# A change to a kernel

A Trainium2 kernel in Tile for eight cores. Each change is traced through the code before it is run; then its result is given, and at the end why.

## The inputs

From the reference program:

~~~python
D_MODEL = 1024
BATCH = 1
SEQ = 1024
DEPTH = 1
CHUNK = 64
LEFT_CHUNKS = 8
BAND = (LEFT_CHUNKS + 1) * CHUNK
ATT_HEADS = 8
ATT_HEAD_DIM = 64
ATT_WIDTH = ATT_HEADS * ATT_HEAD_DIM
MAX_REL = 128
LRU_WIDTH = D_MODEL
LRU_BLOCKS = 16
LRU_BLOCK = LRU_WIDTH // LRU_BLOCKS
CONV_WIDTH = 4
LRU_C = 8.0
D_FF = 2816
N_SUB = 3
EPS = 1e-6
PROJ_SIZES = (ATT_WIDTH, ATT_WIDTH, ATT_WIDTH, LRU_WIDTH, LRU_WIDTH, D_MODEL, D_MODEL)
PROJ_WIDTH = sum(PROJ_SIZES)
kernel_name = "hybrid_chunked_attn_rglru_macaron_block"
_drawn_inputs = setup_float32
def setup_float32(seed: int = 0) -> dict:
    key = jax.random.key(0)
    ks = jax.random.split(key, 24)
    L, D, F, W = DEPTH, D_MODEL, D_FF, LRU_WIDTH
    nrm = lambda k, shape, fan_in: jax.random.normal(k, shape, jnp.float32) * (fan_in ** -0.5)
    u = jax.random.uniform(ks[20], (L, W), jnp.float32, 0.9, 0.999)
    p = u ** (1.0 / LRU_C)
    lam = jnp.log(p) - jnp.log1p(-p)
    return {
        "x": jax.random.normal(ks[0], (BATCH, SEQ, D), jnp.float32),
        "c": jax.random.normal(ks[1], (BATCH, D), jnp.float32),
        "w_ada": nrm(ks[2], (L, D, N_SUB * 3 * D), D) * 0.5,
        "b_ada": 0.02 * jax.random.normal(ks[3], (L, N_SUB * 3 * D), jnp.float32),
        "norm_pre": 1.0 + 0.05 * jax.random.normal(ks[4], (L, N_SUB, D), jnp.float32),
        "norm_post": 1.0 + 0.05 * jax.random.normal(ks[5], (L, N_SUB, D), jnp.float32),
        "ffn1_w_gu": nrm(ks[6], (L, D, 2 * F), D),
        "ffn1_w_down": nrm(ks[7], (L, F, D), F),
        "w_in": nrm(ks[8], (L, D, PROJ_WIDTH), D),
        "rel_bias": 0.5 * jax.random.normal(ks[9], (L, ATT_HEADS, 2 * MAX_REL + 1), jnp.float32),
        "conv_w": nrm(ks[10], (L, CONV_WIDTH, W), CONV_WIDTH),
        "conv_b": 0.02 * jax.random.normal(ks[11], (L, W), jnp.float32),
        "lru_wa": nrm(ks[12], (L, LRU_BLOCKS, LRU_BLOCK, LRU_BLOCK), LRU_BLOCK),
        "lru_ba": 0.02 * jax.random.normal(ks[13], (L, W), jnp.float32),
        "lru_wx": nrm(ks[14], (L, LRU_BLOCKS, LRU_BLOCK, LRU_BLOCK), LRU_BLOCK),
        "lru_bx": 0.02 * jax.random.normal(ks[15], (L, W), jnp.float32),
        "lru_lambda": lam,
        "w_att_o": nrm(ks[16], (L, ATT_WIDTH, D), ATT_WIDTH),
        "w_rec_o": nrm(ks[17], (L, W, D), W),
        "w_out": nrm(ks[18], (L, D, D), D),
        "ffn2_w_gu": nrm(ks[19], (L, D, 2 * F), D),
        "ffn2_w_down": nrm(ks[21], (L, F, D), F),
    }
def setup_float32(seed=0):
    import zlib
    import numpy as np
    out = dict(_drawn_inputs(seed))
    spreads = {}
    factors = {'norm_post': 3.156, 'rel_bias': 3.193, 'conv_b': 3.043, 'lru_ba': 26.935, 'lru_bx': 8.0}
    for name, (base, spread) in spreads.items():
        noise = np.random.default_rng([zlib.crc32(name.encode()), seed]).standard_normal(out[name].shape)
        drawn = base * np.exp(spread * noise) if base else spread * noise
        out[name] = __import__('jax').numpy.asarray(drawn.astype(out[name].dtype))
    for name, factor in factors.items():
        out[name] = (out[name] * factor).astype(out[name].dtype)
    return out
def setup_inputs():
    return {k: jnp.asarray(v).astype(jnp.bfloat16) for k, v in setup_float32(0).items()}
~~~

## The kernel

This version passes the check below.

~~~python
import concourse.bass as bass
from concourse import mybir
from concourse.kernels.custom_comms.operand import DstId, get_peer_info, remote_transfer
from concourse.libnrt import PhysicalAddress, logical_to_physical_core_id
BF = mybir.dt.bfloat16
F32 = mybir.dt.float32
ACTF = mybir.ActivationFunctionType
ALU = mybir.AluOpType
AX = mybir.AxisListType
EIGHT = ("core_a", "core_b", "hbm")
D = 1024
DFF = 2816
FL = DFF // 8
EPS = 1e-6
NEG = -1.0e30
def input_shard_spec():
    return {
        "x": (None, EIGHT, None),
        "c": (None, EIGHT),
        "w_ada": (None, EIGHT, None),
        "rel_bias": (None, EIGHT, None),
        "conv_w": (None, None, EIGHT),
        "conv_b": (None, EIGHT),
        "lru_wa": (None, EIGHT, None, None),
        "lru_ba": (None, EIGHT),
        "lru_wx": (None, EIGHT, None, None),
        "lru_bx": (None, EIGHT),
        "lru_lambda": (None, EIGHT),
    }
def kernel(tc, ins, outs):
    nc = tc.nc
    out = outs[0]
    GROUP = [list(range(8))]
    pid = nc.sync.partition_id()
    from contextlib import ExitStack
    with ExitStack() as es:
        P = lambda name, bufs=1, **k: es.enter_context(tc.sbuf_pool(name=name, bufs=bufs, **k))
        dst = P("dst")
        cst = P("cst")
        wts = P("wts")
        reg = P("reg")
        work = P("work", 2)
        psum = es.enter_context(tc.psum_pool(name="mm", bufs=4))
        psum2 = es.enter_context(tc.psum_pool(name="mm2", bufs=2))
        es.enter_context(tc.manual_schedule(engines={mybir.EngineType.PE}))
        hta = dst.tile([128, 8, 8, 128], BF, name="hta")
        htb = dst.tile([128, 8, 8, 128], BF, name="htb")
        ract = dst.tile([128, 22, 128], BF, name="ract")
        rrec = dst.tile([128, 8, 128], BF, name="rrec")
        rg = dst.tile([128, 8, 256], BF, name="rg")
        ratt = dst.tile([128, 4, 128], BF, name="ratt")
        rmod0 = dst.tile([128, 8, 16], F32, name="rmod0")
        rmod1 = dst.tile([128, 8, 56], F32, name="rmod1")
        def after(dma, *insts):
            for i in insts:
                tc.add_manual_dep(dma.ins, i.ins.name, mybir.DependencyInfo(mybir.DependencyClass.Sync, mybir.DependencyReason.DATA),
                                  reason="load behind the exchange")
        def behind(inst, prev):
            tc.add_manual_dep(inst.ins, prev.ins.name, mybir.DependencyInfo(mybir.DependencyClass.NoSync, mybir.DependencyReason.DATA),
                              reason="issue order")
            return inst
        xb0 = cst.tile([128, 1024], BF, name="xb0")
        nc.sync.dma_start(out=xb0[:], in_=ins["x"][0])
        ccol = cst.tile([128, 1], BF, name="ccol")
        nc.sync.dma_start(out=ccol[:], in_=ins["c"][0].rearrange("(p o) -> p o", o=1))
        rb = cst.tile([1, 257], BF, name="rb")
        rflip = cst.tile([128, 2], BF, name="rflip")
        ada = wts.tile([128, 9216], BF, name="ada", tag="A")
        nc.sync.dma_start(out=ada[:, 0:2048], in_=ins["w_ada"][0][:, 0:2048])
        def load_gu(name):
            g = wts.tile([128, 8, FL], BF, name=name + "g", tag="wg")
            u = wts.tile([128, 8, FL], BF, name=name + "u", tag="wu")
            src = ins[name][0]
            d = nc.sync.dma_start(out=g[:], in_=src[:, bass.ds(pid * FL, FL)].rearrange("(k p) f -> p k f", p=128))
            second = lambda: nc.sync.dma_start(out=u[:], in_=src[:, bass.ds(pid * FL + DFF, FL)].rearrange("(k p) f -> p k f", p=128))
            return g, u, d, second
        wg1, wu1, _, load_u1 = load_gu("ffn1_w_gu")
        vrow = cst.tile([128, 128], BF, name="vrow")
        nc.sync.dma_start(out=vrow[0:72, :], in_=ins["b_ada"][0].rearrange("(j p) -> j p", p=128))
        nc.sync.dma_start(out=vrow[72:96, :], in_=ins["norm_pre"][0].rearrange("s (j p) -> (s j) p", p=128))
        nc.sync.dma_start(out=vrow[96:120, :], in_=ins["norm_post"][0].rearrange("s (j p) -> (s j) p", p=128))
        def load_down(name, *behind):
            t = reg.tile([128, 22, 1024], BF, name=name, offset=0)
            src = ins[name][0].rearrange("(R t q) d -> t R q d", t=22, q=16)
            for a in range(22):
                after(nc.sync.dma_start(out=t[:, a, :], in_=src[a]), *behind)
            return t
        vrow2 = cst.tile([8, 128], BF, name="vrow2")
        wina = wts.tile([128, 8, 384], BF, name="wina")
        winb = wts.tile([128, 8, 320], BF, name="winb")
        win = ins["w_in"][0]
        def load_win(dst_ap, base, n):
            d = nc.sync.dma_start(out=dst_ap, in_=win[:, bass.ds(pid * n + base, n)].rearrange("(k p) f -> p k f", p=128))
            after(d, lastac)
        def load_mixer():
            load_win(wina[:, :, 128:256], 1536, 128)
            load_win(wina[:, :, 0:64], 0, 64)
            load_win(wina[:, :, 64:128], 512, 64)
            load_win(wina[:, :, 256:384], 2560, 128)
            load_win(winb[:, :, 0:64], 1024, 64)
            load_win(winb[:, :, 64:192], 3584, 128)
            load_win(winb[:, :, 192:320], 4608, 128)
        ident = cst.tile([128, 128], BF, name="ident")
        anti = cst.tile([128, 128], BF, name="anti")
        halfi = cst.tile([128, 128], BF, name="halfi")
        ones = cst.tile([128, 128], BF, name="ones")
        nhalf = cst.tile([128, 1], F32, name="nhalf")
        warm = cst.tile([128, 1], F32, name="warm")
        nc.vector.memset(nhalf[:], -0.5)
        nc.scalar.activation(out=warm[:], in_=nhalf[:], func=ACTF.Silu)
        nc.vector.memset(ident[:], 0.0)
        nc.vector.memset(ones[:], 1.0)
        nc.vector.memset(anti[:], 0.0)
        nc.vector.memset(halfi[:], 0.0)
        for t, v, pat, base in ((ident, 1.0, -1, 0), (anti, 1.0, 1, -127), (halfi, 0.5, -1, 0)):
            nc.gpsimd.affine_select(out=t[:], in_=t[:], compare_op=ALU.not_equal, fill=v, base=base,
                                    pattern=[[pat, 128]], channel_multiplier=1)
        bh = cst.tile([128, 640], BF, name="bh")
        wab = cst.tile([128, 128], BF, name="wab")
        wxb = cst.tile([128, 128], BF, name="wxb")
        def load_small():
            nc.sync.dma_start(out=rflip[:], in_=ins["rel_bias"][0, 0, 0:256].rearrange("(a p) -> p a", p=128))
            nc.sync.dma_start(out=rb[:], in_=ins["rel_bias"][0])
            nc.sync.dma_start(out=vrow2[0:4, :], in_=ins["conv_w"][0])
            for i, n in enumerate(["conv_b", "lru_ba", "lru_bx", "lru_lambda"]):
                nc.sync.dma_start(out=vrow2[4 + i:5 + i, :], in_=ins[n][:, :])
            nc.gpsimd.memset(wab[:], 0.0)
            nc.gpsimd.memset(wxb[:], 0.0)
            for b in range(2):
                s = slice(64 * b, 64 * b + 64)
                nc.sync.dma_start(out=wab[s, s], in_=ins["lru_wa"][0, b])
                nc.sync.dma_start(out=wxb[s, s], in_=ins["lru_wx"][0, b])
        def position_bias():
            rrow = cst.tile([1, 768], BF, name="rrow")
            rr = nc.vector.tensor_copy(out=rrow[:, 0:512], in_=rb[:, 256:257].to_broadcast([1, 512]))
            behind(rr, last0[2])
            pfl = psum.tile([1, 256], F32, name="pfl", tag="mm")
            nc.tensor.matmul(pfl[:, 0:128], lhsT=rflip[:, 1:2], rhs=anti[:], start=True, stop=True)
            nc.tensor.matmul(pfl[:, 128:256], lhsT=rflip[:, 0:1], rhs=anti[:], start=True, stop=True)
            nc.vector.tensor_copy(out=rrow[:, 512:768], in_=pfl[:])
            rdram = nc.dram_tensor("rdram", [768], BF)
            nc.sync.dma_start(out=rdram[:].rearrange("(o n) -> o n", o=1), in_=rrow[:])
            hankel = bass.AP(tensor=rdram, offset=0, ap=[[1, 128], [1, 640]])
            nc.sync.dma_start(out=bh[:], in_=hankel)
        es.enter_context(tc.collective(
            replica_groups=GROUP,
            shared_outs=[hta[:], htb[:], ract[:], rrec[:], rg[:], ratt[:], rmod0[:], rmod1[:]],
            sems=28,
        ))
        cc = tc._current_collective
        semi = iter(cc.sems)
        def send(dst_ap, src_ap, acq, **kw):
            s = next(semi)
            inc = cc.remote_dma_broadcast_einops(dst_ap, src_ap, remote_sem=s, **kw)
            cc.wait_inc(s, inc, acquire=[acq])
        def rsqrt(ms):
            r = work.tile([128, 1], F32, name="rstd")
            nc.gpsimd.tensor_tensor(out=r[:], in0=ms, in1=nhalf[:], op=ALU.pow)
            return r
        PIECES = ((0, 1), (1, 3), (3, 6), (6, 8))
        def keep_warm(n):
            pw = psum2.tile([128, 512], F32, name="pw", tag="ps")
            for i in range(n):
                nc.tensor.matmul(pw[:], lhsT=ident[:], rhs=xb0[:, 0:512], start=True, stop=True)
        def transposes(srcs, scl, shf, hsrc, ht):
            last = []
            for n, (k0, k1) in enumerate(PIECES):
                pt = psum.tile([128, k1 - k0, 128], F32, name="ptn", tag="mm")
                for kk in range(k0, k1):
                    for i, (xs, dg) in enumerate(srcs):
                        nc.tensor.matmul(pt[:, kk - k0, :], lhsT=xs[:, kk * 128:(kk + 1) * 128], rhs=dg[:], start=(i == 0), stop=(i == len(srcs) - 1))
                if scl is None:
                    eng = nc.scalar.copy if n % 2 else nc.vector.tensor_copy
                    last.append(eng(out=hsrc[:, k0:k1, :], in_=pt[:]))
                else:
                    for kk in range(k0, k1):
                        o = hsrc[:, kk, :]
                        sc, sf = scl[:, kk:kk + 1], shf[:, kk:kk + 1]
                        if n % 2:
                            last.append(nc.scalar.activation(out=o, in_=pt[:, kk - k0, :], func=ACTF.Identity, scale=sc, bias=sf))
                        else:
                            last.append(nc.vector.tensor_scalar(out=o, in0=pt[:, kk - k0, :], scalar1=sc, scalar2=sf, op0=ALU.mult, op1=ALU.add))
                dv = ht[:, :, k0:k1, :]
                send(dv.rearrange("p r k t -> p r (k t)"), hsrc[:, k0:k1, :].rearrange("p k t -> p (k t)"), dv,
                     repeat="R p f -> S p R f")
            return last
        cact = cst.tile([128, 1], BF, name="cact")
        nc.scalar.activation(out=cact[:], in_=ccol[:], func=ACTF.Silu)
        hs0 = work.tile([128, 8, 128], BF, name="hs", tag="hs", bufs=1)
        junk = work.tile([128, 1024], BF, name="junk", tag="junk", bufs=1)
        ss0 = cst.tile([128, 1], F32, name="ss0")
        ss1 = cst.tile([128, 1], F32, name="ss1")
        nc.scalar.activation(out=junk[:, 0:512], in_=xb0[:, 0:512], func=ACTF.Square, accum_out=ss0[:])
        nc.vector.scalar_tensor_tensor(out=junk[:, 512:1024], in0=xb0[:, 512:1024], scalar=1.0, in1=xb0[:, 512:1024],
                                       op0=ALU.mult, op1=ALU.mult, accum_out=ss1[:])
        nc.vector.tensor_scalar_add(out=ss1[:], in0=ss1[:], scalar1=D * EPS)
        sxx = cst.tile([128, 1], F32, name="sxx0")
        nc.vector.tensor_scalar(out=sxx[:], in0=ss0[:], scalar1=ss1[:], scalar2=1.0 / D, op0=ALU.add, op1=ALU.mult)
        r0 = rsqrt(sxx[:])
        dg0 = work.tile([128, 128], BF, name="dgn")
        nc.vector.tensor_scalar_mul(out=dg0[:], in0=ident[:], scalar1=r0[:])
        def ada_piece(j0, j1, rm):
            n = j1 - j0
            pm = psum.tile([128, n], F32, name="pm", tag="mm")
            for j in range(n):
                nc.tensor.matmul(pm[:, j:j + 1], lhsT=ada[:, (j0 + j) * 128:(j0 + j + 1) * 128], rhs=cact[:], start=True, stop=True)
            sm = cst.tile([128, n], F32, name=f"sm{j0}")
            cp = nc.vector.tensor_copy(out=sm[:], in_=pm[:])
            send(rm[:], sm[:], rm[:], repeat="R p f -> S p R f")
            return cp
        smc = ada_piece(0, 16, rmod0)
        last0 = transposes([(xb0, dg0)], None, None, hs0, hta)
        after(load_u1(), *last0)
        mod = cst.tile([128, 72], F32, name="mod")
        scl0 = cst.tile([128, 8], F32, name="scl0")
        arrived = []
        def bulk1():
            d = nc.sync.dma_start(out=ada[:, 2048:9216], in_=ins["w_ada"][0][:, 2048:9216])
            after(d, *arrived)
            load_small()
            return load_down("ffn1_w_down", *arrived)
        wreco = wts.tile([128, 8, 1024], BF, name="wreco")
        watto = wts.tile([128, 4, 1024], BF, name="watto")
        pvec = psum.tile([128, 128], F32, name="pvec", tag="mm")
        nc.tensor.matmul(pvec[:, 0:120], lhsT=vrow[0:120, :], rhs=ident[0:120, 0:120], start=True, stop=True)
        vec = cst.tile([128, 128], F32, name="vec")
        nc.vector.tensor_copy(out=vec[:, 0:120], in_=pvec[:, 0:120])
        def mod_finish(j0, j1, rm):
            nc.vector.tensor_reduce(out=mod[:, j0:j1], in_=rm[:].rearrange("p r j -> p j r"), axis=AX.X, op=ALU.add)
            nc.vector.tensor_add(out=mod[:, j0:j1], in0=mod[:, j0:j1], in1=vec[:, j0:j1])
        scl = [scl0] + [cst.tile([128, 8], F32, name=f"scl{s}") for s in (1, 2)]
        gcol = [cst.tile([128, 8], F32, name=f"gcol{s}") for s in range(3)]
        grow = [cst.tile([128, 1024], BF, name=f"grow{s}") for s in range(3)]
        shf = [mod[:, 24 * s:24 * s + 8] for s in range(3)]
        def mk_scl(s):
            nc.vector.scalar_tensor_tensor(out=scl[s][:], in0=mod[:, 24 * s + 8:24 * s + 16], scalar=1.0,
                                           in1=vec[:, 72 + 8 * s:80 + 8 * s], op0=ALU.add, op1=ALU.mult)
        def mk_gate(s):
            nc.vector.scalar_tensor_tensor(out=gcol[s][:], in0=mod[:, 24 * s + 16:24 * s + 24], scalar=(0.5, 1.0, 0.5)[s],
                                           in1=vec[:, 96 + 8 * s:104 + 8 * s], op0=ALU.mult, op1=ALU.mult)
            dgg = work.tile([128, 8, 128], BF, name="dgg", tag="junk", bufs=1)
            nc.vector.tensor_tensor(out=dgg[:], in0=ident[:].unsqueeze(1).to_broadcast([128, 8, 128]),
                                    in1=gcol[s][:].unsqueeze(2).to_broadcast([128, 8, 128]), op=ALU.mult)
            pb = psum2.tile([128, 1024], F32, name="pb", tag="ps")
            for h in range(2):
                nc.tensor.matmul(pb[:, h * 512:(h + 1) * 512], lhsT=ones[:], rhs=dgg[:, 4 * h:4 * h + 4, :], start=True, stop=True)
            nc.scalar.copy(out=grow[s][:], in_=pb[:])
        mod_finish(0, 16, rmod0)
        mk_scl(0)
        for k in range(8):
                v = hta[:, :, k, :]
                i = nc.vector.tensor_scalar(out=v, in0=v, scalar1=scl[0][:, k:k + 1], scalar2=shf[0][:, k:k + 1], op0=ALU.mult, op1=ALU.add)
                if k == 0:
                    arrived.append(i)
        wd1 = bulk1()
        dcw = cst.tile([128, 4, 128], BF, name="dcw")
        hba = cst.tile([128, 2], F32, name="hba")
        sp = cst.tile([128, 1], F32, name="sp")
        ch = cst.tile([128, 1], F32, name="ch")
        nch = cst.tile([128, 1], F32, name="nch")
        def lru_vectors():
            pvec = psum.tile([128, 128], F32, name="pvec", tag="mm")
            nc.tensor.matmul(pvec[:, 0:8], lhsT=vrow2[:], rhs=ident[0:8, 0:8], start=True, stop=True)
            nc.vector.tensor_copy(out=vec[:, 120:128], in_=pvec[:, 0:8])
            for j in range(4):
                nc.vector.tensor_scalar_mul(out=dcw[:, j, :], in0=ident[:], scalar1=vec[:, 120 + j:121 + j])
            nc.vector.tensor_scalar_mul(out=hba[:], in0=vec[:, 125:127], scalar1=0.5)
            nc.scalar.activation(out=sp[:], in_=vec[:, 127:128], func=ACTF.Softplus, scale=-1.0)
            nc.vector.tensor_scalar_mul(out=ch[:], in0=sp[:], scalar1=-4.0)
            nc.vector.tensor_scalar_mul(out=nch[:], in0=sp[:], scalar1=2.0)
        TS = ((0, 8), (8, 16), (16, 22))
        def ffn_up(ht, wg, wu, hook=None, g_first=False):
            tiles = []
            def g_mm(i, ks):
                t0, t1 = TS[i]
                m = (t1 - t0) * 16
                if len(tiles) <= i:
                    tiles.append((m, [psum.tile([128, 512], F32, name="pg", tag="mm") for _ in range(2)]))
                for k in ks:
                    for h in range(2):
                        nc.tensor.matmul(tiles[i][1][h][0:m, :], lhsT=wg[:, k, t0 * 16:t1 * 16], rhs=ht[:, 4 * h:4 * h + 4, k, :], start=(k == 0), stop=(k == 7))
            def u_mm(i, ks, pu):
                t0, t1 = TS[i]
                m = (t1 - t0) * 16
                for k in ks:
                    for h in range(2):
                        nc.tensor.matmul(pu[0:m, h, :], lhsT=wu[:, k, t0 * 16:t1 * 16], rhs=ht[:, 4 * h:4 * h + 4, k, :], start=(k == 0), stop=(k == 7))
            if g_first:
                g_mm(0, range(8))
                g_mm(1, range(8))
            for i, (t0, t1) in enumerate(TS):
                if i == 2 and hook is not None:
                    hook()
                cs = slice(t0 * 16, t1 * 16)
                pu = psum2.tile([128, 2, 512], F32, name="pu", tag="ps")
                for k in range(8):
                    if not (g_first and i < 2):
                        g_mm(i, (k,))
                    u_mm(i, (k,), pu)
                m, pg = tiles[i]
                ac = work.tile([128, 1024], BF, name="ac")
                for h in range(2):
                    sg = work.tile([128, 512], BF, name="sg")
                    nc.scalar.activation(out=sg[0:m, :], in_=pg[h][0:m, :], func=ACTF.Silu)
                    la = nc.vector.tensor_tensor(out=ac[0:m, h * 512:(h + 1) * 512], in0=pu[0:m, h, :], in1=sg[0:m, :], op=ALU.mult)
                dv = ract[:, t0:t1, :]
                send(dv, ac[0:m].rearrange("p (s f) -> p s f", s=8), dv, rearrange="R (t q) S f -> S (R q) t f", sizes=dict(q=16))
            return la
        COLSF = (slice(0, 512), slice(512, 896), slice(896, 1024))
        COLSM = (slice(0, 512), slice(512, 768), slice(768, 1024))
        def out_tiles(cols):
            return [psum.tile([128, c.stop - c.start], F32, name="py", tag="mm") for c in cols]
        def ffn_down(wd, hook=None):
            py = out_tiles(COLSF)
            for i, (t0, t1, h) in enumerate(((0, 8, 0), (8, 16, 0), (0, 16, 1), (16, 22, 0), (16, 22, 1), (0, 22, 2))):
                for t in range(t0, t1):
                    nc.tensor.matmul(py[h][:], lhsT=ract[:, t, :], rhs=wd[:, t, COLSF[h]], start=(t == 0), stop=(t == 21))
                if hook is not None:
                    hook(i)
            return py
        def norm_chain(py, hcs, s, x_f, x_b, sxx, xname, final=False):
            ssy = work.tile([128, 3], F32, name="ssy", bufs=1)
            syy = work.tile([128, 3], F32, name="syy", bufs=1)
            sxy = work.tile([128, 3], F32, name="sxy", bufs=1)
            yg = work.tile([128, 1024], BF, name="yg", bufs=1)
            sy0 = work.tile([128, 1], F32, name="sy0", bufs=1)
            w = lambda h: hcs[h].stop - hcs[h].start
            dve, act = [], []
            def run(seq, inst):
                if seq:
                    behind(inst, seq[-1])
                seq.append(inst)
            def square(dst_t, src, h):
                junk = work.tile([128, 512], BF, name="junka", tag="junka")
                run(act, nc.scalar.activation(out=junk[:, 0:w(h)], in_=src, func=ACTF.Square, scale=1.0 / 32, accum_out=dst_t[:, h:h + 1]))
            def gated(h):
                run(dve, nc.vector.tensor_tensor(out=yg[:, hcs[h]], in0=py[h][:], in1=grow[s][:, hcs[h]], op=ALU.mult))
            def cross(h):
                junk = work.tile([128, 512], BF, name="junkv", tag="junkv")
                run(dve, nc.vector.scalar_tensor_tensor(out=junk[:, 0:w(h)], in0=yg[:, hcs[h]], scalar=2.0 / D, in1=x_b[:, hcs[h]],
                                                        op0=ALU.mult, op1=ALU.mult, accum_out=sxy[:, h:h + 1]))
            add = lambda o, i0, i1: run(dve, nc.vector.tensor_add(out=o, in0=i0, in1=i1))
            ms = work.tile([128, 1], F32, name="ms")
            for h in range(3):
                square(ssy, py[h][:], h)
                if h == 1:
                    if not final:
                        square(syy, yg[:, hcs[0]], 0)
                elif h == 2:
                    add(ms[:], sy0[:], ssy[:, 2:3])
                    r = rsqrt(ms[:])
                gated(h)
                if h == 0:
                    run(dve, nc.vector.tensor_scalar_add(out=sy0[:], in0=ssy[:, 0:1], scalar1=EPS))
                elif h == 1:
                    add(sy0[:], sy0[:], ssy[:, 1:2])
                if not final:
                    cross(h)
            if not final:
                for h in (1, 2):
                    square(syy, yg[:, hcs[h]], h)
                    add(sxy[:, 0:1], sxy[:, 0:1], sxy[:, h:h + 1])
                    add(syy[:, 0:1], syy[:, 0:1], syy[:, h:h + 1])
            if final:
                x3 = work.tile([128, 1024], BF, name=xname, tag="junk", bufs=1)
                for h in range(4):
                    hc = slice(h * 256, (h + 1) * 256)
                    nc.vector.scalar_tensor_tensor(out=x3[:, hc], in0=yg[:, hc], scalar=r[:], in1=x_f[:, hc], op0=ALU.mult, op1=ALU.add)
                return x3
            t1 = work.tile([128, 1], F32, name="t1", bufs=1)
            nc.vector.tensor_scalar(out=t1[:], in0=syy[:, 0:1], scalar1=r[:], scalar2=sxy[:, 0:1], op0=ALU.mult, op1=ALU.add)
            sxn = cst.tile([128, 1], F32, name="sx" + xname)
            nc.vector.tensor_scalar(out=sxn[:], in0=t1[:], scalar1=r[:], scalar2=sxx[:], op0=ALU.mult, op1=ALU.add)
            r2 = rsqrt(sxn[:])
            dga = work.tile([128, 128], BF, name="dgna")
            dgb = work.tile([128, 128], BF, name="dgnb")
            nc.vector.tensor_scalar(out=dga[:], in0=ident[:], scalar1=r[:], scalar2=r2[:], op0=ALU.mult, op1=ALU.mult)
            nc.scalar.activation(out=dgb[:], in_=ident[:], func=ACTF.Copy, scale=r2[:])
            return yg, r, [(yg, dga), (x_b, dgb)], sxn
        def mod_rest():
            ada_piece(16, 72, rmod1)
            lru_vectors()
            position_bias()
        def gates(i):
            if i in (1, 2):
                mk_gate(i - 1)
        lastac = ffn_up(hta, wg1, wu1, mod_rest, g_first=True)
        load_mixer()
        after(nc.sync.dma_start(out=watto[:], in_=ins["w_att_o"][0].rearrange("(p t) d -> p t d", t=4)), lastac)
        mod_finish(16, 72, rmod1)
        mk_scl(1)
        mk_scl(2)
        py1 = ffn_down(wd1, gates)
        wout = wts.tile([128, 8, 1024], BF, name="wout", tag="A")
        yg1, rr1, srcs, sxx1 = norm_chain(py1, COLSF, 0, xb0, xb0, sxx, "x1")
        keep_warm(12)
        hs1 = work.tile([128, 8, 128], BF, name="hs", tag="hs", bufs=1)
        last1 = transposes(srcs, scl[1], shf[1], hs1, htb)
        x1 = cst.tile([128, 1024], F32, name="x1")
        after(nc.scalar.activation(out=warm[:], in_=nhalf[:], func=ACTF.Gelu_apprx_tanh), *last1)
        i = nc.vector.scalar_tensor_tensor(out=x1[:], in0=yg1[:], scalar=rr1[:], in1=xb0[:], op0=ALU.mult, op1=ALU.add)
        after(i, *last1)
        x1b = work.tile([128, 1024], BF, name="xbf", bufs=1)
        nc.vector.tensor_copy(out=x1b[:], in_=x1[:])
        wg2, wu2, d, load_u2 = load_gu("ffn2_w_gu")
        d = (d, load_u2())
        d = (nc.sync.dma_start(out=wreco[:], in_=ins["w_rec_o"][0].rearrange("(k p) d -> p k d", p=128)),) + d + (
            nc.sync.dma_start(out=wout[:], in_=ins["w_out"][0].rearrange("(k p) d -> p k d", p=128)),)
        for i in d:
            after(i, *last1)
        for r, c in ((slice(64, 128), slice(576, 640)), (slice(0, 64), slice(0, 64))):
            after(nc.vector.memset(bh[r, c], NEG), *last1)
        off = [0]
        def rt(shape, dt, name, nbuf=1):
            sz = 1
            for v in shape[1:]:
                sz *= v
            sz *= 4 if dt == F32 else 2
            sz = -(-sz // 32) * 32
            t = [reg.tile(shape, dt, name=f"{name}{i}", offset=off[0] + i * sz) for i in range(nbuf)]
            off[0] += sz * nbuf
            assert off[0] <= 22 * 2048, off[0]
            return t[0] if nbuf == 1 else t
        xrp = rt([128, 1028], BF, "xrp")
        xc = rt([128, 1024], BF, "xc")
        tr = rt([128, 1024], F32, "tr")
        aa = rt([128, 1024], F32, "aa")
        ti = rt([128, 1024], BF, "ti")
        sq = rt([128, 1024], BF, "sq")
        bb = rt([128, 1024], BF, "bb")
        gy = rt([128, 1024], BF, "gy")
        rec = rt([128, 1024], BF, "rec")
        qk = rt([128, 1024], BF, "qk")
        kp = rt([128, 1024], BF, "kp")
        vv = rt([128, 8, 128], BF, "vv")
        gs = rt([128, 8, 256], BF, "gs")
        ats = rt([64, 8, 128], BF, "ats")
        pe = rt([128, 640], BF, "pe", 3)
        pT = rt([128, 5, 128], BF, "pT", 2)
        after(nc.vector.memset(xrp[:, 0:4], 0.0), *last1)
        after(nc.vector.memset(kp[64:128, :], 0.0), *last1)
        after(nc.vector.memset(vv[:, :, 64:128], 0.0), *last1)
        keep_warm(8)
        pxr = [psum.tile([128, 512], F32, name="pxr", tag="mm") for _ in range(2)]
        pqk = [psum.tile([128, 512], F32, name="pqk", tag="mm") for _ in range(2)]
        pyr = psum2.tile([128, 2, 512], F32, name="pyr", tag="ps")
        def proj(lo, pp, ks):
            for k in ks:
                for h in range(2):
                    nc.tensor.matmul(pp[h], lhsT=wina[:, k, lo:lo + 128], rhs=htb[:, 4 * h:4 * h + 4, k, :], start=(k == 0), stop=(k == 7))
        def conv(h):
            pc = psum.tile([128, 512], F32, name="pc", tag="mm")
            for j in range(4):
                nc.tensor.matmul(pc[:], lhsT=dcw[:, j, :], rhs=xrp[:, h * 512 + 1 + j:h * 512 + 513 + j], start=(j == 0), stop=(j == 3))
            nc.vector.tensor_scalar_add(out=xc[:, h * 512:(h + 1) * 512], in0=pc[:], scalar1=vec[:, 124:125])
        yr = (pyr[:, 0, :], pyr[:, 1, :])
        for k in range(8):
            proj(128, (pxr[0][:], pxr[1][:]), (k,))
            proj(0, (pqk[0][:], pqk[1][:]), (k,))
        nc.vector.tensor_copy(out=xrp[:, 4:516], in_=pxr[0][:])
        nc.scalar.copy(out=xrp[:, 516:1028], in_=pxr[1][:])
        proj(256, yr, (0, 1))
        conv(0)
        proj(256, yr, (2, 3))
        conv(1)
        for h in range(2):
            hs = slice(h * 512, (h + 1) * 512)
            nc.scalar.activation(out=qk[:, hs], in_=pqk[h][:], func=ACTF.Copy, scale=0.125)
            nc.vector.tensor_copy(out=kp[0:64, hs], in_=pqk[h][64:128, :])
        def gate_mm(h):
            hs = slice(h * 512, (h + 1) * 512)
            for w, o, b in ((wab, tr, 0), (wxb, ti, 1)):
                pr = psum.tile([128, 512], F32, name="pr", tag="mm")
                nc.tensor.matmul(pr[:], lhsT=w[:], rhs=xc[:, hs], start=True, stop=True)
                nc.scalar.activation(out=o[:, hs], in_=pr[:], func=ACTF.Tanh, scale=0.5, bias=hba[:, b:b + 1])
        proj(256, yr, (4, 5))
        gate_mm(0)
        proj(256, yr, (6, 7))
        gate_mm(1)
        gelu = nc.scalar.activation(out=gy[:], in_=pyr[:].rearrange("p h f -> p (h f)"), func=ACTF.Gelu_apprx_tanh)
        def vproj(R):
            pv = psum.tile([128, 320], F32, name="pv", tag="mm")
            for k in range(8):
                nc.tensor.matmul(pv[:], lhsT=htb[:, R, k, :], rhs=winb[:, k, :], start=(k == 0), stop=(k == 7))
            nc.vector.tensor_copy(out=vv[:, R, 0:64], in_=pv[:, 0:64].rearrange("p (q t) -> p t q", t=4))
            return nc.scalar.activation(out=gs[:, R, :], in_=pv[:, 64:320], func=ACTF.Tanh, scale=0.5)
        span = lambda R: (max(0, R - 4), R + 1 - max(0, R - 4))
        def scores(R):
            b0, nb = span(R)
            nk = nb * 128
            j0 = (b0 - (R - 4)) * 128
            ps = psum2.tile([128, 640], F32, name="ps", tag="ps")
            for a, b in ((0, min(nk, 512)), (512, nk)):
                if b <= a:
                    continue
                nc.tensor.matmul(ps[:, a:b], lhsT=qk[:, R * 128:(R + 1) * 128], rhs=kp[:, b0 * 128 + a:b0 * 128 + b], start=True, stop=False)
                nc.tensor.matmul(ps[:, a:b], lhsT=anti[:], rhs=bh[:, j0 + a:j0 + b], start=False, stop=True)
            nm = work.tile([128, 1], F32, name="nm")
            nc.vector.reduce_max(out=nm[:], in_=ps[:, 0:nk], axis=AX.X, negate=True)
            su = work.tile([128, 1], F32, name="su")
            ex = nc.scalar.activation(out=pe[R % 3][:, 0:nk], in_=ps[:, 0:nk], func=ACTF.Exp, bias=nm[:], accum_out=su[:])
            ri = work.tile([128, 1], F32, name="ri")
            nc.vector.reciprocal(out=ri[:], in_=su[:])
            dg = work.tile([128, 128], BF, name="dga", bufs=3)
            nc.vector.tensor_scalar_mul(out=dg[:], in0=ident[:], scalar1=ri[:])
            return dg, su, ex
        def ptrans(R, dg):
            b0, nb = span(R)
            for a, b in ((0, min(nb, 4)), (4, nb)):
                if b <= a:
                    continue
                ptp = psum.tile([128, 4, 128], F32, name="ptp", tag="mm")
                for kb in range(a, b):
                    nc.tensor.matmul(ptp[:, kb - a, :], lhsT=pe[R % 3][:, kb * 128:(kb + 1) * 128], rhs=dg[:], start=True, stop=True)
                if a == 0:
                    tail = nc.scalar.copy(out=pT[R % 2][:, a:b, :], in_=ptp[:, 0:b - a, :])
                else:
                    nc.vector.tensor_copy(out=pT[R % 2][:, a:b, :], in_=ptp[:, 0:b - a, :])
            return tail
        def pvmul(R):
            b0, nb = span(R)
            po = psum.tile([128, 128], F32, name="po", tag="mm")
            for kb in range(nb):
                nc.tensor.matmul(po[:], lhsT=vv[:, b0 + kb, :], rhs=pT[R % 2][:, kb, :], start=(kb == 0), stop=(kb == nb - 1))
            nc.vector.tensor_copy(out=ats[:, R, :], in_=po[0:64, :])
        dgs = {}
        dgs[0], _, ex0 = scores(0)
        vproj(0)
        t1 = vproj(1)
        dgs[1], _, ex1 = scores(1)
        nc.scalar.activation(out=bb[:], in_=tr[:], func=ACTF.Tanh, scale=nch[:], bias=nch[:])
        root = behind(behind(nc.scalar.activation(out=sq[:], in_=bb[:], func=ACTF.Sqrt, scale=0.25), t1), gelu)
        pre = behind(nc.scalar.activation(out=warm[:], in_=nhalf[:], func=ACTF.Exp), root)
        behind(ex0, pre)
        behind(ex1, pre)
        for R in (2, 3, 4):
            behind(vproj(R), ex1)
        behind(nc.scalar.activation(out=aa[:], in_=tr[:], func=ACTF.Exp, scale=ch[:], bias=ch[:]), ex1)
        for h in range(2):
            hs = slice(h * 512, (h + 1) * 512)
            nc.vector.scalar_tensor_tensor(out=xc[:, hs], in0=ti[:, hs], scalar=1.0, in1=xc[:, hs], op0=ALU.add, op1=ALU.mult)
            nc.gpsimd.tensor_tensor(out=xc[:, hs], in0=xc[:, hs], in1=sq[:, hs], op=ALU.mult)
        def rec_half(h):
            for k in range(8):
                nc.tensor.matmul(prec[:, h, :], lhsT=rrec[:, k, :], rhs=wreco[:, k, h * 512:(h + 1) * 512], start=(k == 0), stop=(k == 7))
        for R in range(8):
            if R + 2 < 8:
                dgs[R + 2], su7, _ = scores(R + 2)
            tail = ptrans(R, dgs[R])
            if R < 2:
                hs = slice(R * 512, (R + 1) * 512)
                nc.vector.scalar_tensor_tensor(out=bb[:, hs], in0=aa[:, hs], scalar=1.0, in1=xc[:, hs], op0=ALU.add, op1=ALU.mult)
                nc.vector.tensor_tensor_scan(out=tr[:, hs], data0=aa[:, hs], data1=bb[:, hs], initial=tr[:, 511:512] if R else 0.0, op0=ALU.mult, op1=ALU.add)
                nc.gpsimd.tensor_tensor(out=rec[:, hs], in0=tr[:, hs], in1=gy[:, hs], op=ALU.mult)
            if R == 2:
                send(rrec[:], rec[:].rearrange("p (s f) -> p s f", s=8), rrec[:], rearrange="R p S f -> S p R f")
            if R + 5 < 8:
                vproj(R + 5)
            if R == 3:
                send(rg[:], gs[:], rg[:], rearrange="R p S f -> S p R f")
            if R == 6:
                prec = psum2.tile([128, 2, 512], F32, name="prec", tag="ps")
            if R >= 6:
                rec_half(R - 6)
            if R >= 1:
                pvmul(R - 1)
        pvmul(7)
        send(ratt[:], ats[:], ratt[:], rearrange="R (t q) S f -> S (R q) t f", sizes=dict(q=16))
        behind(nc.scalar.activation(out=warm[:], in_=nhalf[:], func=ACTF.Silu), tail)
        m12 = [work.tile([128, 1024], BF, name=f"m{i}", bufs=1) for i in range(2)]
        g4 = lambda ap: ap.rearrange("p (r f) -> p r f", r=4)
        for h in range(2):
            nc.vector.scalar_tensor_tensor(out=g4(m12[0][:, h * 512:(h + 1) * 512]), in0=rg[:, 4 * h:4 * h + 4, 128:256], scalar=1.0,
                                           in1=g4(prec[:, h, :]), op0=ALU.add, op1=ALU.mult)
        mgT = work.tile([128, 8, 128], BF, name="mgT", bufs=1)
        for h in range(2):
            pa = psum.tile([128, 512], F32, name="pa", tag="mm")
            for t in range(4):
                nc.tensor.matmul(pa[:], lhsT=ratt[:, t, :], rhs=watto[:, t, h * 512:(h + 1) * 512], start=(t == 0), stop=(t == 3))
            nc.vector.scalar_tensor_tensor(out=g4(m12[1][:, h * 512:(h + 1) * 512]), in0=rg[:, 4 * h:4 * h + 4, 0:128], scalar=1.0,
                                           in1=g4(pa[:]), op0=ALU.add, op1=ALU.mult)
        for h in range(2):
            pt = psum.tile([128, 4, 128], F32, name="ptm", tag="mm")
            for k in range(4):
                kk = 4 * h + k
                for i in range(2):
                    nc.tensor.matmul(pt[:, k, :], lhsT=m12[i][:, kk * 128:(kk + 1) * 128], rhs=halfi[:], start=(i == 0), stop=(i == 1))
            nc.vector.tensor_copy(out=mgT[:, 4 * h:4 * h + 2, :], in_=pt[:, 0:2, :])
            nc.scalar.copy(out=mgT[:, 4 * h + 2:4 * h + 4, :], in_=pt[:, 2:4, :])
        py2 = out_tiles(COLSM)
        for h in range(3):
            for k in range(8):
                nc.tensor.matmul(py2[h][:], lhsT=mgT[:, k, :], rhs=wout[:, k, COLSM[h]], start=(k == 0), stop=(k == 7))
        yg2, rr2, srcs, sxx2 = norm_chain(py2, COLSM, 1, x1, x1b, sxx1, "x2")
        keep_warm(12)
        hs2 = work.tile([128, 8, 128], BF, name="hs", tag="hs", bufs=1)
        last2 = transposes(srcs, scl[2], shf[2], hs2, hta)
        x2 = cst.tile([128, 1024], F32, name="x2")
        after(nc.vector.scalar_tensor_tensor(out=x2[:], in0=yg2[:], scalar=rr2[:], in1=x1[:], op0=ALU.mult, op1=ALU.add), *last2)
        wd2 = load_down("ffn2_w_down", *last2)
        keep_warm(8)
        ffn_up(hta, wg2, wu2)
        py3 = ffn_down(wd2, lambda i: mk_gate(2) if i == 1 else None)
        x3 = norm_chain(py3, COLSF, 2, x2, None, None, "x3", final=True)
        nc.sync.dma_start(out=out[0, 0:128, :], in_=x3[:])
        ov = out[0].rearrange("(r p) d -> p r d", p=128)
        o3 = [htb[:, 2 * h:2 * h + 2].rearrange("p r k t -> p (r k t)").rearrange("p (r f) -> p r f", r=8) for h in range(4)]
        osem = [next(semi) for _ in range(4)]
        for arm in tc.SwitchCoreId([mybir.EngineType.Pool], n=512):
            rank = arm.logical % 8
            root = PhysicalAddress.from_phys(logical_to_physical_core_id(arm.logical - rank, arm.node_id_4), node_id=arm.node_id_4)
            for h in range(4 if rank else 0):
                cc.remote_dma_fused([remote_transfer(
                    dst_ids=[DstId(rid=root.rid, pnc=root.pnc)], dma_engine_mask=get_peer_info(arm.pa, root).peer_dma_mask,
                    remote_sem=osem[h].sem, src=x3[:, h * 256:(h + 1) * 256], dst=o3[h][:, rank, :])])
            if rank == 0:
                peers = [PhysicalAddress.from_phys(logical_to_physical_core_id(arm.logical + r, arm.node_id_4), node_id=arm.node_id_4) for r in range(1, 8)]
                inc = sum(bin(get_peer_info(p, root).peer_dma_mask).count("1") for p in peers)
                for h in range(4):
                    cc.wait_inc(osem[h], inc, acquire=[o3[h]])
        for h in range(4):
            nc.sync.dma_start(out=ov[:, 1:8, h * 256:(h + 1) * 256], in_=o3[h][:, 1:8])
~~~

## The check

Each version is built for the chip and then run in the instruction-level simulator with its race detector on. The run must end, and the outputs must be finite and agree with the reference within bounds. A version can fail by a data race, a semaphore race, a deadlock, NaN or inf, wrong values, a read of memory that it has not written, or a refusal by the build. The simulator fills memory that was never written with NaN and refuses most reads of bytes that still belong to an earlier tile. Tile gives a tile its slot at its first write; tiles of one tag take their slots in the order in which the code first writes them, while other ready work may be reordered; a deadlock over slots is found when the kernel is built.

## Change 1, to the kernel above

~~~diff
--- before.py
+++ after.py
@@ -459,9 +459,8 @@
             proj(0, (pqk[0][:], pqk[1][:]), (k,))
         nc.vector.tensor_copy(out=xrp[:, 4:516], in_=pxr[0][:])
         nc.scalar.copy(out=xrp[:, 516:1028], in_=pxr[1][:])
-        proj(256, yr, (0, 1))
+        proj(256, yr, (0,))
         conv(0)
-        proj(256, yr, (2, 3))
         conv(1)
         for h in range(2):
             hs = slice(h * 512, (h + 1) * 512)
@@ -473,10 +472,10 @@
                 pr = psum.tile([128, 512], F32, name="pr", tag="mm")
                 nc.tensor.matmul(pr[:], lhsT=w[:], rhs=xc[:, hs], start=True, stop=True)
                 nc.scalar.activation(out=o[:, hs], in_=pr[:], func=ACTF.Tanh, scale=0.5, bias=hba[:, b:b + 1])
-        proj(256, yr, (4, 5))
         gate_mm(0)
-        proj(256, yr, (6, 7))
+        proj(256, yr, (1,))
         gate_mm(1)
+        proj(256, yr, range(2, 8))
         gelu = nc.scalar.activation(out=gy[:], in_=pyr[:].rearrange("p h f -> p (h f)"), func=ACTF.Gelu_apprx_tanh)
         def vproj(R):
             pv = psum.tile([128, 320], F32, name="pv", tag="mm")
@@ -524,24 +523,24 @@
                 nc.tensor.matmul(po[:], lhsT=vv[:, b0 + kb, :], rhs=pT[R % 2][:, kb, :], start=(kb == 0), stop=(kb == nb - 1))
             nc.vector.tensor_copy(out=ats[:, R, :], in_=po[0:64, :])
         dgs = {}
+        tl = nc.scalar.activation(out=bb[:], in_=tr[:], func=ACTF.Tanh, scale=nch[:], bias=nch[:])
+        behind(gelu, tl)
+        root = behind(nc.scalar.activation(out=sq[:], in_=bb[:], func=ACTF.Sqrt, scale=0.25), gelu)
+        pre = behind(nc.scalar.activation(out=warm[:], in_=nhalf[:], func=ACTF.Exp), root)
         dgs[0], _, ex0 = scores(0)
-        vproj(0)
-        t1 = vproj(1)
+        v0 = vproj(0)
         dgs[1], _, ex1 = scores(1)
-        nc.scalar.activation(out=bb[:], in_=tr[:], func=ACTF.Tanh, scale=nch[:], bias=nch[:])
-        root = behind(behind(nc.scalar.activation(out=sq[:], in_=bb[:], func=ACTF.Sqrt, scale=0.25), t1), gelu)
-        pre = behind(nc.scalar.activation(out=warm[:], in_=nhalf[:], func=ACTF.Exp), root)
         behind(ex0, pre)
         behind(ex1, pre)
-        for R in (2, 3, 4):
-            behind(vproj(R), ex1)
+        for v in (v0, vproj(1), vproj(2)):
+            behind(v, ex1)
         behind(nc.scalar.activation(out=aa[:], in_=tr[:], func=ACTF.Exp, scale=ch[:], bias=ch[:]), ex1)
         for h in range(2):
             hs = slice(h * 512, (h + 1) * 512)
             nc.vector.scalar_tensor_tensor(out=xc[:, hs], in0=ti[:, hs], scalar=1.0, in1=xc[:, hs], op0=ALU.add, op1=ALU.mult)
             nc.gpsimd.tensor_tensor(out=xc[:, hs], in0=xc[:, hs], in1=sq[:, hs], op=ALU.mult)
-        def rec_half(h):
-            for k in range(8):
+        def rec_half(h, k0, k1):
+            for k in range(k0, k1):
                 nc.tensor.matmul(prec[:, h, :], lhsT=rrec[:, k, :], rhs=wreco[:, k, h * 512:(h + 1) * 512], start=(k == 0), stop=(k == 7))
         for R in range(8):
             if R + 2 < 8:
@@ -549,22 +548,24 @@
             tail = ptrans(R, dgs[R])
             if R < 2:
                 hs = slice(R * 512, (R + 1) * 512)
-                nc.vector.scalar_tensor_tensor(out=bb[:, hs], in0=aa[:, hs], scalar=1.0, in1=xc[:, hs], op0=ALU.add, op1=ALU.mult)
+                nc.gpsimd.tensor_tensor(out=tr[:, hs], in0=aa[:, hs], in1=xc[:, hs], op=ALU.mult)
+                nc.gpsimd.tensor_tensor(out=bb[:, hs], in0=tr[:, hs], in1=xc[:, hs], op=ALU.add)
                 nc.vector.tensor_tensor_scan(out=tr[:, hs], data0=aa[:, hs], data1=bb[:, hs], initial=tr[:, 511:512] if R else 0.0, op0=ALU.mult, op1=ALU.add)
                 nc.gpsimd.tensor_tensor(out=rec[:, hs], in0=tr[:, hs], in1=gy[:, hs], op=ALU.mult)
             if R == 2:
                 send(rrec[:], rec[:].rearrange("p (s f) -> p s f", s=8), rrec[:], rearrange="R p S f -> S p R f")
-            if R + 5 < 8:
-                vproj(R + 5)
-            if R == 3:
+            if R + 3 < 8:
+                vproj(R + 3)
+            if R == 4:
                 send(rg[:], gs[:], rg[:], rearrange="R p S f -> S p R f")
             if R == 6:
                 prec = psum2.tile([128, 2, 512], F32, name="prec", tag="ps")
             if R >= 6:
-                rec_half(R - 6)
+                rec_half(0, 4 * (R - 6), 4 * (R - 5))
             if R >= 1:
                 pvmul(R - 1)
         pvmul(7)
+        rec_half(1, 0, 8)
         send(ratt[:], ats[:], ratt[:], rearrange="R (t q) S f -> S (R q) t f", sizes=dict(q=16))
         behind(nc.scalar.activation(out=warm[:], in_=nhalf[:], func=ACTF.Silu), tail)
         m12 = [work.tile([128, 1024], BF, name=f"m{i}", bufs=1) for i in range(2)]
~~~

### Trace

1. Hunks in order.
   - Hunk a: before `conv(0)` only k=0 of `proj(256, yr, ...)` stays, and the (2, 3) call goes. Touches `pyr` (tag "ps", 2 banks) and `wina`.
   - Hunk b: the (4, 5) and (6, 7) calls go; k=1 lands between the gates and `range(2, 8)` after `gate_mm(1)`.
   - Hunk c: `tl` (`tr` to `bb`), `root` and `pre` move ahead of `scores(0)`; `gelu` is put behind `tl`; the ACT halves of `vproj` 0, 1, 2 go behind `ex1`; `vproj(3)` and `vproj(4)` leave this block.
   - Hunk d: `rec_half` takes a k range.
   - Hunk e: the DVE op making `bb` becomes two Pool ops through `tr`; `vproj(R + 3)`; the `rg` send moves to R == 4.
   - Hunk f: `rec_half(0, ...)` is split over R=6 and 7; `rec_half(1, 0, 8)` follows `pvmul(7)`.

2. Does the `pyr` group still contain each k once? Calls are (0,), (1,), 2..7, with `start=(k == 0)` and `stop=(k == 7)`. Each h has its own 2 KiB bank. PE matmuls between them write `pc` and `pr` from the "mm" pool, in other banks. The PSUM page says `first_mm` clears bits only in its own bank and quadrants, so interleaved groups elsewhere leave these bits alone. `gelu` reads both halves and comes after the k=7 matmuls by a tracked read-after-write. The sum is complete.

3. Are the "mm" slots available with the shorter PE filling? The four slots hold `pxr0`, `pxr1`, `pqk0`, `pqk1`. `pc` of `conv(0)` needs `pxr0` free, which the DVE copy to `xrp[:, 4:516]` gives; `pc` of `conv(1)` needs the ACT copy to `xrp[:, 516:1028]`. `conv(0)` reads columns 1 to 515; `conv(1)` reads 513 to 1027. `pr` then needs a free slot, which the evacuation of `pqk` by the `qk` and `kp` copies gives. None of these readers waits on the removed `proj` calls. PE merely stalls longer.

4. `behind(gelu, tl)` makes an instruction written earlier wait for one written later. Is there a cycle? `tl` reads `tr`, `nch` and writes `bb`. `tr` is written by the two w=`wab` tanh instructions of `gate_mm(0)` and `gate_mm(1)`, whose matmuls precede `range(2, 8)` on PE. `nch` comes from `lru_vectors`, much earlier. `bb` has its own name and offset in `reg`, so its first write is not queued behind that of `gy`. `tl` therefore needs nothing from `gelu`. Chain: tanh, `tl`, `gelu`, `root`, `pre`, `ex0`/`ex1`. It is acyclic so far.

5. Slots of "ps" (two of 2 banks): the `pw` of `keep_warm(8)`, `pyr`, then `ps` of R=0 and R=1. `ps0` takes the slot of `pw`; `ps1` needs `pyr` released, so `gelu` done. PE order is `scores(0)`, `vproj(0)`, `scores(1)`, `vproj(1)`, `vproj(2)`. The `scores(1)` matmul waits for `gelu`, which needs only `proj` and `tl`, both ahead of it. `ex1` then needs `ps1`, `nm` and `pre`. `ps2` needs `ex0`. There is no loop here.

6. Can the delayed ACT halves of `vproj` starve "mm"? `v0` must wait for `ex1`, so `pv0` is held while PE issues `scores(1)`, which takes no "mm" slot. Then `pv1`, `pv2` make three held, and `ptp` of `ptrans(0)` takes the fourth. `vproj(3)` needs a fifth: `pv0` is released once `ex1` and `v0` run. `ex1` depends on PE work already issued before `vproj(1)`. With three delayed tiles and four slots even `ptrans(0)` needs no release from them. At R=1: `scores(3)`, `ptrans(1)`, `vproj(4)`, `pvmul(0)`, each waiting only for evacuations of earlier tiles. The deadlock question ends negative.

7. Work tags `nm`, `su`, `ri` have two slots. `nm2` needs `ex0` finished, `su2` needs reciprocal 0, and `ri2` needs `dg0` written. `dga` has three: `dg3` at R=1 needs `ptrans(0)` finished, and that is ahead on PE. `pe[R % 3]`: `scores(3)` overwrites `pe[0]` after `ptrans(0)` read it.

8. Is every `vv` block present before it is read? Before the loop: 0, 1, 2. In the loop R=0 gives 3, R=1 gives 4, R=4 gives 7. `pvmul(R - 1)` reads blocks up to R-1. At R=1 block 0, at R=7 block 6, last block 7: all written. The zero columns 64:128 come from the earlier memset.

9. Does the `rg` send carry full `gs`? `vproj(7)` is called at R=4 ahead of `if R == 4: send(rg...)`. The eight `gs[:, R, :]` writes precede it. The order of `next(semi)` stays `rrec`, `rg`, `ratt`, and no send is added; each core uses the same semaphore for the same transfer. `rg` has no earlier content on peers to be overwritten.

10. New Pool arithmetic. `tr = aa * xc`, then `bb = tr + xc`, equal to the former `(aa + 1) * xc`. All operands are in SBUF, as GpSimd requires. Mixed F32 and BF inputs with a BF output form no reduction. R=0 uses columns 0:512, R=1 columns 512:1024.

11. Is old `tr` still wanted when Pool overwrites it? Readers are `tl` and the `aa` activation (`in_=tr[:]`), both written earlier in the code; the Pool op also reads `aa`, so it follows by data. `xc` was multiplied by `sq` beforehand. At R=1 the scan takes `tr[:, 511:512]`: the R=1 Pool product touches only 512 upward, so the R=0 scan result survives. The scan replaces the product in `tr[:, hs]` after `bb` has read it. `bb` itself was read by `root`, which feeds `sq` and then `xc`.

12. The GpSimd page warns that consecutive Pool instructions do not order different Q7 cores. Here each partition p reads only partition p, and core k owns the same 16 partitions in both, so the product-to-add step stays on one core. The dependency is tracked by Tile anyway.

13. `prec`: at R=6 k 0..3 and at R=7 k 4..7 of h=0, `start` at 0, `stop` at 7; then h=1 with k 0..7, in the second bank. `prec` is created at R=6, after `scores(7)` at R=5, so no later `ps` tile contends. `pvmul` writes "mm" banks. The `m12[0]` read of half 0 may overlap PE on half 1, at most in another bank. Both halves precede their reads in code.

14. Can `rrec` not arrive because of PE order? Its send needs `rec`, hence `aa`, scans and `gelu`; none needs PE work after R=6 on any core. The `ratt` send needs `ats`, and `pvmul(7)` precedes `rec_half(1, 0, 8)`. Later remote writes to `htb` come after peers have received `ratt`, which follows the last `vproj` on PE. No cross-core loop or overwrite appears.

15. Weighing: no fault was found. The riskiest new access is Pool writing `tr` while it is still an input of `tl` and `aa`; `in0=aa[:, hs]` together with tracked write-after-read closes it. The riskiest order is `behind(gelu, tl)`, closed by the gate matmuls standing ahead of `range(2, 8)`. The forecast is that the version will pass.

Verdict before the run: it passes the check (chance of passing: 88 in 100).

### Result

The version passed the check.

## Why change 1 passed

A near version read memory that it had not written, or went out of bounds:

~~~text
concourse.bass_interp.WorkerFailure: Worker process crashed during simulation: 1 (exit code 1), 2 (exit code 1), 3 (exit code 1), 4 (exit code 1), 5 (exit code 1), 6 (exit code 1), 7 (exit code 1), 8 (exit code 1)
Worker 1 raised RuntimeError: Attempt to read data for sbuf tensor gs0_731 (id: 114) accessed memory that's potentially conflicting with
- ffn1_w_down_274 (line 83, id: 56)
(The other workers' errors are in this exception's `raised`, and on stderr.)
~~~

From that version to this one:

~~~diff
--- before.py
+++ after.py
@@ -557,5 +557,5 @@
             if R + 3 < 8:
                 vproj(R + 3)
-            if R == 3:
+            if R == 4:
                 send(rg[:], gs[:], rg[:], rearrange="R p S f -> S p R f")
             if R == 6:
~~~

The place most likely to break is the `rg` send, which reads all of `gs`. Blocks of `gs` are written one per `vproj(R)`. The change replaces `vproj(R + 5)` with `vproj(R + 3)`, so block 7 is written at R=4, no longer at R=2. The line `if R == 4:` puts the send behind it: blocks 0 to 2 come before the loop and 3 to 7 at R=0 to 4, so all eight are written first.

The near version kept `if R == 3:`. There only blocks 0 to 6 were written, and `send(rg[:], gs[:], ...)` read block 7 too. `gs` lies in `reg` at bytes 28704 to 32800, inside the 45056 bytes of the earlier `ffn1_w_down` tile, which starts at `offset=0`. Block 7's 512 bytes, from 32288, still belonged to it, which is the pair the message names: `gs0_731` against `ffn1_w_down_274`.

The rule comes from the check as stated and the message: most reads of bytes that still belong to an earlier tile are refused until the new tile writes them, this send's read of `gs` among them. Tile orders a read after writes that stand before it in the code; it cannot supply a write that stands later. In the starting kernel `vproj(7)` ran at R=2, before the send at R=3.

The trace in hindsight. The forecast was right. Step 9 decided it: it places `vproj(7)` at R=4 ahead of the send and counts eight block writes. Step 8 gives the same block schedule for `vv`. Step 15 ranked the `tr` overwrite and `behind(gelu, tl)` as the riskiest places, whereas the only near run shown failed at the send of step 9. The pass settles, for the build and the simulator, the doubts over "mm" and "ps" slots, the `gelu` edge and the Pool rewrite of `tr`. Chip behaviour is not run.

To carry over. When a change delays the per-block writes of a tile that is later sent whole, list the trip at which each block is written and check that the send stands, in code order, after the last one.
